# Transformer block with retention, convolution mixing and expert-choice mixture of experts

A Trainium2 kernel in Tile, and a series of changes to it. Each change is traced through the code, then its result is given.

The first part normalises and modulates the tokens, runs four retention heads and four convolution groups as matmuls on operands split into high and low F32R parts, and projects the result with `wo_mm`. The second part routes 512 tokens to 16 experts, gathers 64 tokens per expert with one-hot matmuls, runs the gated feed-forward and adds the weighted results into `acc`. Weights arrive through a queue of `Piece` objects: `pump` takes a slot from `free`, SP issues the load, and `done` returns the slot unless it is in `held`. PE does the matmuls into PSUM banks, ACT and DVE evacuate them, and POOL does SBUF-only work. Python generators interleave the instruction order, and Tile makes the waits and grants the slots.

## The inputs

The reference program's inputs, by name, type and shape:

~~~text
x: float32 [1, 512, 1024]
c: float32 [1, 1024]
ctx: float32 [1, 256, 1024]
c_ctx: float32 [1024]
w_ada: float32 [1, 1024, 6144]
b_ada: float32 [1, 6144]
pre_mix_g: float32 [1, 1024]
post_mix_g: float32 [1, 1024]
pre_ffn_g: float32 [1, 1024]
post_ffn_g: float32 [1, 1024]
w_in: float32 [1, 1024, 3584]
conv_w: float32 [1, 3, 512]
conv_b: float32 [1, 512]
ret_decay_logit: float32 [1, 2, 4]
ret_norm_g: float32 [1, 512]
w_out: float32 [1, 1024, 1024]
w_router: float32 [1, 1024, 16]
b_router: float32 [1, 16]
w_gate: float32 [1, 16, 1024, 2048]
w_up: float32 [1, 16, 1024, 2048]
w_down: float32 [1, 16, 2048, 1024]
~~~

## The kernel

This version passes the check below. Parts that the changes do not touch are left out, as marked.

~~~python
from collections import deque
from contextlib import ExitStack
import numpy as np
import concourse.bass as bass
import concourse.tile as tile
from concourse import mybir
from concourse._compat import with_exitstack
F32 = mybir.dt.float32
F32R = mybir.dt.float32r
I32 = mybir.dt.int32
AF = mybir.ActivationFunctionType
ALU = mybir.AluOpType
AX = mybir.AxisListType
PSUM = bass.MemoryType.PSUM
D = 1024
N = 512
NB = N // 128
M = 256
MB = M // 128
KC = D // 128
H = 4
HD = 128
E = 16
CAP = 64
F = 2048
GW = 64
SLOTW = 2048
KSCALE = float(HD) ** -0.5
_COLS = {}
_NCOL = 0
# ... lines 31 to 36 left out
def block_kernel(ctx: ExitStack, tc: tile.TileContext, sm_d, crow_d, rope_d, x_d, ctx_d, ada_d, adat_d, wh_d, wc_d, wo_d,
                 wg_d, wu_d, wd_d, out_d):
    nc = tc.nc
    PE, ACT, DVE, POOL, SP = nc.tensor, nc.scalar, nc.vector, nc.gpsimd, nc.sync
    ctx.enter_context(tc.manual_schedule())
    mm = PE.matmul
    MUL, ADD, SUB = ALU.mult, ALU.add, ALU.subtract
    const = ctx.enter_context(tc.tile_pool(name="const", bufs=1))
    arena = ctx.enter_context(tc.tile_pool(name="arena", bufs=1))
    mix_sb, mix_ps = ExitStack(), ExitStack()
    tmpp = mix_sb.enter_context(tc.tile_pool(name="mixtmp", bufs=1))
    pp = mix_ps.enter_context(tc.tile_pool(name="mixps", bufs=1, space=PSUM))
    def slot(i, shape, dtype=F32, name=None):
        return arena.tile(shape, dtype, tag=f"slot{i}", name=name or f"slot{i}")
# ... lines 51 to 56 left out
    class Piece:
        def __init__(self, shape, srcs):
            self.shape, self.srcs, self.t, self.i, self.ready = shape, srcs, None, None, 1e9
        def load(self):
            self.i = i = free.popleft()
            self.t = moe_slots[i](self.shape) if i in moe_slots else slot(i, self.shape)
            for sel, src in self.srcs:
                SP.dma_start(out=self.t if sel is None else self.t[:, sel], in_=src)
            queued[0] = max(queued[0], clock[0]) + 2.9
            self.ready = queued[0] + 3.0
        def done(self):
            if self.i not in held:
                free.append(self.i)
                pump()
    class Direct:
        def __init__(self, out, src):
            self.out, self.src = out, src
        def load(self):
            SP.dma_start(out=self.out, in_=self.src)
    def pump():
        while pending and (free or isinstance(pending[0], Direct)):
            pending.popleft().load()
    def queue(shape, srcs):
        p = Piece(shape, srcs)
        pending.append(p)
        return p
    ada = {}
    whead = [[None, None] for _ in range(H)]
    wconv = [[None, None] for _ in range(H)]
    def q_ada(i):
        ada[i] = [queue([128, 4, 512], [(None, ada_d[i, :, 4 * h:4 * h + 4])]) for h in range(2)]
    def q_head(g, hs=(0, 1)):
        for h in hs:
            whead[g][h] = queue([128, 4, 512], [(None, wh_d[g, :, 4 * h:4 * h + 4])])
    def q_conv(g, hs=(0, 1)):
        for h in hs:
            wconv[g][h] = queue([128, 4, 384], [(None, wc_d[g, :, 4 * h:4 * h + 4])])
    sm = const.tile([128, _NCOL], F32, name="sm")
    rope = tmpp.tile([128, 6, 192], F32, name="rope")
    crow = tmpp.tile([128, D], F32, name="crow")
    xs0 = [slot(11, [128, 2, D], name="x01"), slot(12, [128, 2, D], name="x23")]
    cxt = slot(13, [128, 2, D], name="ctxraw")
    pending.append(Direct(sm, sm_d))
    for b in range(NB):
        pending.append(Direct(xs0[b // 2][:, b % 2], x_d[b * 128:(b + 1) * 128]))
    q_ada(0)
    q_conv(0, (0,))
# ... lines 104 to 109 left out
    for b in range(MB):
        pending.append(Direct(cxt[:, b], ctx_d[b * 128:(b + 1) * 128]))
    pending.append(Direct(rope, rope_d))
    pending.append(Direct(crow, crow_d))
    def q_order(names):
        for nm in names.split():
            kind, g, h = nm[0], int(nm[1:-1]), "ab".index(nm[-1])
            if kind == "a":
                ada.setdefault(g, [None, None])[h] = queue([128, 2, D], [(None, adat_d[g - 4, :, 2 * h:2 * h + 2])])
            else:
                (q_head if kind == "h" else q_conv)(g, (h,))
    q_order("h1a a4a a4b h1b a5a a5b c1a a6a c1b a6b h2a a7a h2b a7b a8a a8b c2a a9a c2b h3a a9b a10a h3b a10b a11a a11b "
            "c3a c3b")
    wo_rows = [4, 5, 6, 0, 1, 2, 3, 7]
    wout = [queue([128, 2, D], [(s, wo_d[128 * wo_rows[2 * j + s]:128 * wo_rows[2 * j + s] + 128]) for s in range(2)])
            for j in range(4)]
    wgate, wup, wdown = [], [], []
    for e in range(E):
        wgate.append([queue([128, F], [(None, wg_d[e, 128 * k:128 * k + 128])]) for k in range(8)])
        wup.append([queue([128, F], [(None, wu_d[e, 128 * k:128 * k + 128])]) for k in range(8)])
        if e < E - 1:
            wdown.append([queue([128, 2, D], [(None, wd_d[e, 256 * k:256 * k + 256].rearrange("(c p) d -> p c d", c=2))])
                          for k in range(8)])
        else:
            def src(r, n, k):
                return wd_d[e, r:r + 128 * n, 512 * (k // 4):512 * (k // 4) + 512].rearrange("(c p) d -> p c d", c=n)
            wdown.append([queue([128, 4, 512], [(None, src(512 * (k % 4), 4, k))]) for k in range(7)])
            wdown[e].append(queue([128, 4, 512], [(slice(c, c + 1), src(1536 + 128 * c, 1, 7)) for c in range(4)]))
    free.extend([6, 7, 8, 9, 10, 14])
    pump()
    def col(name):
        a, b = _COLS[name]
        return sm[:, a:b]
    ident = col("ident")
    wr = col("w_r").rearrange("p (k e) -> p k e", k=KC)
    def bank(shape=(128, 512)):
        return pp.tile(list(shape), F32, tag="m", name="m", bufs=3)
    hcount = [0]
    def hbank(i=None, shape=(128, 512)):
        if i is None:
            i = hcount[0] % 4
            hcount[0] += 1
        return pp.tile(list(shape), F32, tag=f"h{i}", name=f"h{i}")
    mhalf = const.tile([128, 8], F32, name="mhalf")
    DVE.memset(mhalf, -0.5)
    def rsqrt(out, ms, eps, ms2=None):
        if ms2 is None:
            DVE.tensor_scalar(out, ms, eps, None, op0=ADD)
        else:
            DVE.tensor_scalar(out, ms, ms2, eps, op0=ADD, op1=ADD)
        POOL.tensor_tensor(out, out, mhalf[:, :out.shape[1]], op=ALU.pow)
    crep = const.tile([128, KC, 32], F32, name="crep")
    for s, nm in ((0, "c"), (1, "cc")):
        ACT.activation(crep[:, :, 16 * s:16 * s + 16], col(nm).unsqueeze(2).to_broadcast([128, KC, 16]), AF.Silu)
    b1 = const.tile([128, 8], F32, name="b1")
    DVE.tensor_scalar(b1, col("b_ada")[:, 8:16], 1.0, None, op0=ADD)
    lg = const.tile([128, 8], F32, name="lg")
    lgn = const.tile([128, 8], F32, name="lgn")
    lgo = const.tile([128, 8], F32, name="lgo")
    def decay_logs():
        lt = tmpp.tile([128, 4, 8], F32, tag="yn", name="lt")
# ... lines 171 to 187 left out
    def decay_tables(h):
        dl = tmpp.tile([128, 896], F32, tag="dl", name="dl")
        dc = tmpp.tile([128, 640], F32, tag="dc", name="dc")
        rel = tmpp.tile([128, 896], F32, tag="rtmp", name="rel")
# ... lines 192 to 203 left out
    msx = const.tile([128, 8], F32, name="msx")
    rsx = const.tile([128, 8], F32, name="rsx")
    def row_norm(blocks, c0):
        n = len(blocks)
        junk = tmpp.tile([128, D], F32, tag="rtmp", name="junk")
        for b, t in enumerate(blocks):
            ACT.activation(junk, t, AF.Square, scale=1.0 / 32.0, accum_out=msx[:, c0 + b:c0 + b + 1])
        rsqrt(rsx[:, c0:c0 + n], msx[:, c0:c0 + n], 1e-6)
        for b, t in enumerate(blocks):
            DVE.tensor_scalar(t, t, rsx[:, c0 + b:c0 + b + 1], None, op0=MUL)
    sc1 = const.tile([128, KC, 2], F32, name="sc1")
    sh1 = const.tile([128, KC, 2], F32, name="sh1")
    def small_bank():
        return pp.tile([128, 512], F32, tag="hc", name="sb")
    def ada_slice(i):
# ... lines 219 to 226 left out
        sb = tmpp.tile([128, 128], F32, tag="yn", name="adasb")
# ... lines 228 to 232 left out
        def bc(a):
            return a[:, k].unsqueeze(2).to_broadcast([128, 2, 2])
# ... lines 235 to 239 left out
        for k in (2 * i, 2 * i + 1):
# ... lines 241 to 243 left out
            t = tmpp.tile([128, N], F32, tag=("cu", "cy")[k % 2], name="t")
# ... lines 245 to 253 left out
    mods = const.tile([128, 4, KC], F32, name="mods")
# ... lines 255 to 272 left out
    def split_mod(t, ps, hi, lo, k, s):
        DVE.tensor_scalar(t, ps, sc1[:, k, s:s + 1], sh1[:, k, s:s + 1], op0=MUL, op1=ADD)
        ACT.activation(hi, ps, AF.Identity, scale=sc1[:, k, s:s + 1], bias=sh1[:, k, s:s + 1])
        return lambda: DVE.tensor_tensor(lo, t, hi.bitcast(F32), SUB)
    def c_chunks(i, ps):
        for j, k in enumerate((2 * i, 2 * i + 1)):
            for b in range(MB):
                PE.transpose(ps[:, 256 * j + 128 * b:256 * j + 128 * b + 128], cxt[:, b, 128 * k:128 * k + 128], ident)
        t = tmpp.tile([128, 2, M], F32, tag=("rtmp", "yn")[i % 2], name="t")
        s = [split_mod(t[:, j], ps[:, 256 * j:256 * j + 256], hch[:, 2 * i + j], hcl[:, 2 * i + j], 2 * i + j, 1)
             for j in range(2)]
        return lambda: [lo() for lo in s]
# ... lines 285 to 292 left out
    def w_fill():
        while wseq and len(wdone) < ahead[0] and wseq[0][0][wseq[0][1] // 4].t is not None:
            g, k, at, width = wseq.pop(0)
            raw = g[k // 4].t[:, k % 4, at:at + width]
            hi = tmpp.tile([128, 512], F32R, tag="whi", name="whi", bufs=3)[:, :width]
            lo = tmpp.tile([128, 512], F32R, tag="wlo", name="wlo", bufs=3)[:, :width]
            ACT.copy(hi, raw)
            POOL.tensor_tensor(lo, raw, hi.bitcast(F32), SUB)
            if k % 4 == 3 and not (g is whead[0] and at == 0):
                g[k // 4].done()
            wdone.append((hi, lo))
    def w_next():
        w_fill()
        return wdone.popleft()
    head_data = {}
    def ctx_mm(pc, k, hi, lo):
        ch, cl = hch[:, k], hcl[:, k]
        for b in range(MB):
            s = slice(128 * b, 128 * b + 128)
            mm(pc[:, b], ch[:, s], hi, start=(k == 0 and b == 0), stop=False, skip_group_check=True)
            mm(pc[:, b], cl[:, s], hi, start=False, stop=False, skip_group_check=True)
            mm(pc[:, b], ch[:, s], lo, start=False, stop=(k == KC - 1 and b == 1), skip_group_check=True)
    def head_steps(g, first=(0, 1, 2, 3), later_ctx=False):
        ph = [hbank(b) for b in range(NB)]
        if not later_ctx:
            pc = pp.tile([128, MB, 256], F32, tag="hc", name="pc")
# ... lines 319 to 330 left out
        if later_ctx:
            pc = pp.tile([128, MB, 256], F32, tag="hc", name="pc")
            for k in range(KC):
                ctx_mm(pc, k, *w_next())
        qkv = tmpp.tile([128, NB, 384], F32, tag="qkv", name="qkv")
        gate = tmpp.tile([128, NB, 128], F32, tag="gate", name="gate", bufs=2)
        kv = tmpp.tile([128, MB, 256], F32, tag="kv", name="kv")
        rt = tmpp.tile([128, NB, 2, 128], F32, tag="rtmp", name="rt")
        v = [tmpp.tile([128, 6, 128], F32R, tag=f"v{s}", name="v") for s in range(2)]
        for b in range(NB):
            ACT.copy(qkv[:, b], ph[b][:, 0:384])
            ACT.activation(gate[:, b], ph[b][:, 384:512], AF.Silu)
        ACT.copy(kv, pc)
        cos, sin = rope[:, :, 0:64], rope[:, :, 64:192]
        for b in range(NB):
            qk = qkv[:, b, 0:256].rearrange("p (z h e) -> p z h e", z=2, h=2)
            sn = sin[:, 2 + b].rearrange("p (h e) -> p h e", h=2).unsqueeze(1).to_broadcast([128, 2, 2, 64])
            DVE.tensor_tensor(rt[:, b].rearrange("p z (h e) -> p z h e", h=2), qk[:, :, ::-1], sn, MUL)
            qk = qkv[:, b, 0:256].rearrange("p (a e) -> p a e", a=4)
            DVE.tensor_tensor(qk, qk, cos[:, 2 + b].unsqueeze(1).to_broadcast([128, 4, 64]), MUL)
        qk = qkv[:, :, 0:256]
        DVE.tensor_tensor(qk, qk, rt.rearrange("p b z e -> p b (z e)"), ADD)
        ACT.copy(v[0][:, 2:6], qkv[:, :, 256:384])
        k4 = kv[:, :, 0:128].rearrange("p b (h e) -> p b h e", h=2)
        r4 = rt[:, 0:2, 0].rearrange("p b (h e) -> p b h e", h=2)
        DVE.tensor_tensor(r4, k4[:, :, ::-1], sin[:, 0:2].rearrange("p b (h e) -> p b h e", h=2), MUL)
        DVE.tensor_tensor(k4, k4, cos[:, 0:2].unsqueeze(2).to_broadcast([128, 2, 2, 64]), MUL)
        DVE.tensor_tensor(k4, k4, r4, ADD)
        ACT.copy(v[0][:, 0:2], kv[:, :, 128:256])
        DVE.tensor_tensor(v[1][:, 2:6], qkv[:, :, 256:384], v[0][:, 2:6].bitcast(F32), SUB)
        DVE.tensor_tensor(v[1][:, 0:2], kv[:, :, 128:256], v[0][:, 0:2].bitcast(F32), SUB)
        head_data[g] = (qkv, gate, kv, v)
        yield
    mixt = {}
    def split_out(t, dst, g):
        DVE.tensor_tensor(dst[1][:, g], t, dst[0][:, g].bitcast(F32), SUB)
    warm = mhalf[:, 7:8]
    def retention(h):
# ... lines 369 to 371 left out
        qt = [tmpp.tile([128, N], F32R, tag=f"qt{s}", name="qt") for s in range(2)]
        kt = [tmpp.tile([128, 6, 128], F32R, tag=f"kt{s}", name="kt") for s in range(2)]
# ... lines 374 to 388 left out
        def scores(j):
# ... lines 390 to 393 left out
            hi = tmpp.tile([128, N], F32R, tag="shi", name="shi", bufs=2)
            lo = tmpp.tile([128, N], F32R, tag="slo", name="slo", bufs=2)
            t = tmpp.tile([128, N], F32, tag="sf", name="sf")
# ... lines 397 to 401 left out
        def values(j, start, stop):
            hi, lo = sc[j]
            mm(py, v[0][:, j], hi, start=start, stop=False)
            mm(py, v[1][:, j], hi, start=False, stop=False)
            mm(py, v[0][:, j], lo, start=False, stop=stop)
# ... lines 407 to 417 left out
        yt = tmpp.tile([128, N], F32, tag="yt", name="yt")
# ... lines 419 to 424 left out
        st = tmpp.tile([128, NB, 6], F32, tag="bst", name="bst")
        mv = tmpp.tile([128, NB, 2], F32, tag="bmv", name="bmv")
        rs = tmpp.tile([128, NB], F32, tag="brs", name="brs")
# ... lines 428 to 433 left out
        yn = tmpp.tile([128, NB, 128], F32, tag="yn", name="yn")
# ... lines 435 to 445 left out
        t = tmpp.tile([128, N], F32, tag="yt", name="rt32")
# ... lines 447 to 450 left out
    def conv_steps(g, between=None):
        ps = [bank() if g == 0 else hbank(t) for t in range(3)]
        for k in range(KC):
            hi, lo = w_next()
            xh, xl = hxh[k // 4][:, k % 4], hxl[k // 4][:, k % 4]
            for t in range(3):
                s = slice(128 * t, 128 * t + 128)
                mm(ps[t], hi[:, s], xh, start=(k == 0), stop=False)
                mm(ps[t], hi[:, s], xl, start=False, stop=False)
                mm(ps[t], lo[:, s], xh, start=False, stop=(k == KC - 1))
            if k < KC - 1:
                yield
        u = tmpp.tile([128, N], F32, tag="cu", name="cu")
        y = tmpp.tile([128, N], F32, tag="cy", name="cy")
        cb = tmpp.tile([128, N], F32, tag="cb", name="cb")
        ACT.copy(u, ps[0])
        ACT.copy(y, ps[1])
        ACT.copy(cb, ps[2])
        cw = col("conv_w")
        def product():
            DVE.tensor_tensor(u, u, y, MUL)
        def taps():
            ACT.activation(y, u, AF.Identity, scale=cw[:, 4 + g:5 + g], bias=col("conv_b")[:, g:g + 1])
            ur, yr = u.rearrange("p (r w) -> p r w", w=GW), y.rearrange("p (r w) -> p r w", w=GW)
            DVE.scalar_tensor_tensor(yr[:, :, 1:], ur[:, :, :-1], cw[:, g:g + 1], yr[:, :, 1:], op0=MUL, op1=ADD)
            DVE.scalar_tensor_tensor(yr[:, :, :-1], ur[:, :, 1:], cw[:, 8 + g:9 + g], yr[:, :, :-1], op0=MUL, op1=ADD)
            DVE.tensor_tensor(y, y, cb, MUL)
        def split():
            ACT.copy(mixt["c"][0][:, g], y)
            split_out(y, mixt["c"], g)
        if g == 0:
            yield
        later.extend((product, taps, split))
        yield
    later = deque()
    def step(us):
        clock[0] += us
        if later:
            later.popleft()()
        elif ar_next and ar_next[0].ready <= clock[0]:
            next(ar, None)
    zero = tmpp.tile([128, 512], F32, tag="yt", name="zero")
# ... lines 493 to 530 left out
    step(2.5)
    if 14 in free:
        free.remove(14)
        free.append(14)
    held.update((13, 14))
    free.append(13)
    pump()
    next(h0)
    step(2.5)
    r = retention(0)
    for h in range(3):
        for i, _ in enumerate(head_steps(h + 1, (3, 0, 1, 2) if h else (0, 1, 2, 3))):
            for _ in range((1, 1, 2, 2, 2, 2, 2, 0)[i]):
                next(r)
            if h == 0 and i == 2:
                next(c0)
            step(3.2)
        if h == 0:
            mixt["r"] = (slot(13, [128, H, N], F32R, name="rhi"), slot(14, [128, H, N], F32R, name="rlo"))
        if h < 2:
            for i, _ in enumerate(conv_steps(h + 1)):
                if i >= 1:
                    next(r, None)
                step(2.6)
            r = retention(h + 1)
    held.clear()
    held.update((9, 10))
    wo = [(slot(a, [128, 2, D], F32R, name="wohi"), slot(b, [128, 2, D], F32R, name="wolo")) for a, b in ((4, 5),)]
    def wo_slots(a, b):
        wo.append((slot(a, [128, 2, D], F32R, name="wohi"), slot(b, [128, 2, D], F32R, name="wolo")))
    def wo_split(j, s, eng):
        t = wout[j].t[:, s]
        ACT.copy(wo[j][0][:, s], t)
        eng.tensor_tensor(wo[j][1][:, s], t, wo[j][0][:, s].bitcast(F32), SUB)
        if s == 1:
            wout[j].done()
    def wo_mm(dst, b, i, hf):
        row = wo_rows[i]
        src = mixt["c"] if row < 4 else mixt["r"]
        s = slice(128 * b, 128 * b + 128)
        ah, al = src[0][:, row % 4, s], src[1][:, row % 4, s]
        c = slice(512 * hf, 512 * hf + 512)
        wh, wl = wo[i // 2][0][:, i % 2, c], wo[i // 2][1][:, i % 2, c]
        mm(dst, ah, wh, start=(i == 0), stop=False)
        mm(dst, ah, wl, start=False, stop=False)
        mm(dst, al, wh, start=False, stop=(i == 7))
    v1 = const.tile([128, KC], F32, name="v1")
    v2 = const.tile([128, KC], F32, name="v2")
    s2 = const.tile([128, KC], F32, name="s2")
    rb = const.tile([128, E], F32, name="rb")
    vbc = const.tile([128, D], F32, tag="vbc", name="vbc")
    sh2 = mods[:, 1]
    def router_bias():
        ps = bank()
        for k in range(KC):
            mm(ps[:, 0:E], sh2[:, k:k + 1].to_broadcast([128, 128]), wr[:, k], start=(k == 0), stop=(k == KC - 1))
        DVE.tensor_tensor(rb, ps[:, 0:E], col("b_r"), ADD)
    def gate_rows_1():
        for hf in range(2):
            ps = bank()
            for k in range(4):
                mm(ps[:, 128 * k:128 * k + 128], v1[:, 4 * hf + k:4 * hf + k + 1].to_broadcast([128, 128]), ident,
                   start=True, stop=True)
            ACT.copy(vbc[:, 512 * hf:512 * hf + 512], ps)
    last = r
    r = retention(3)
    for i, _ in enumerate(conv_steps(3)):
        if i == 1:
# ... lines 599 to 607 left out
        if i == 4:
            router_bias()
        step(2.6)
        if i in (2, 3):
            wo_split(0, i - 2, POOL)
# ... lines 613 to 619 left out
    for i in range(8):
# ... lines 621 to 624 left out
        if i in (0, 2):
            for s in range(2):
                wo_split(i // 2 + 2, s, POOL)
        step(2.6)
        if i == 0:
            DVE.tensor_tensor(v1, mods[:, 0], col("post_mix"), MUL)
        if i == 4:
            gate_rows_1()
            DVE.tensor_tensor(v2, mods[:, 3], col("post_ffn"), MUL)
            DVE.scalar_tensor_tensor(s2, mods[:, 2], 1.0, col("pre_ffn"), op0=ADD, op1=MUL)
        if i == 5:
            for _ in r:
                pass
    mix_sb.close()
    moe = ctx.enter_context(tc.tile_pool(name="moe", bufs=1, reuse_waits="tile"))
    xp = moe.tile([128, NB, D], F32, name="xp")
    for b in range(NB):
        SP.dma_start(out=xp[:, b], in_=x_d[128 * b:128 * b + 128])
    for i in ("a0", "a1", "zx", "b0", "b1"):
        moe_slots[i] = lambda shape, i=i: moe.tile(shape, F32, tag=i, name=i)
    held.clear()
    held.update(("a0", "a1", "zx"))
    free.extend(["b0", "b1", "a0", "a1", "zx"])
    pump()
    wr2 = moe.tile([128, KC, 32], F32, tag="pg", name="wr2")
    POOL.memset(wr2, 0.0)
    DVE.tensor_tensor(wr2[:, :, 0:E], wr, s2.unsqueeze(2).to_broadcast([128, KC, E]), MUL)
    ms = const.tile([128, NB, 4], F32, name="ms")
    rs1 = const.tile([128, NB], F32, name="rs1")
    rs2 = const.tile([128, NB], F32, name="rs2")
    aff = const.tile([128, NB, E], F32, name="aff")
    rows = moe.tile([E, 2, N], F32, tag="pt", name="rows")
    affT, work = rows[:, 0], rows[:, 1]
    hs = [slice(0, 512), slice(512, 1024)]
    mvt = {}
    pm = {0: po[0:2], 1: po[2:4]}
    def square(src, out):
        sq = moe.tile([128, 512], F32, tag="eq", name="sq")
        ACT.activation(sq, src, AF.Square, scale=1.0 / 32.0, accum_out=out)
    def post_half(b, hf):
        if hf == 0:
            mvt[b] = moe.tile([128, D], F32, tag="ht", name="mv")
        p = pm[b][hf]
        square(p, ms[:, b, hf:hf + 1])
        DVE.tensor_tensor(mvt[b][:, hs[hf]], p, vbc[:, hs[hf]], MUL)
    def post(b):
        rsqrt(rs1[:, b:b + 1], ms[:, b, 0:1], 1e-6, ms[:, b, 1:2])
        post_sum(b)
    def post_sum(b):
        for hf in range(2):
            x = xp[:, b, hs[hf]]
            DVE.scalar_tensor_tensor(x, mvt[b][:, hs[hf]], rs1[:, b:b + 1], x, op0=MUL, op1=ADD)
            square(x, ms[:, b, 2 + hf:3 + hf])
        rsqrt(rs2[:, b:b + 1], ms[:, b, 2:3], 1e-6, ms[:, b, 3:4])
    def turned(src, tag, eng, alloc=hbank):
        xt = moe.tile([128, KC, 128], F32, tag=tag, name="xt")
        for hf in range(2):
            ps = alloc(shape=(128, 4, 128))
            for k in range(4):
                kk = 4 * hf + k
                PE.transpose(ps[:, k], src[:, 128 * kk:128 * kk + 128], ident)
            if eng[hf] is ACT:
                ACT.copy(xt[:, 4 * hf:4 * hf + 4], ps)
            else:
                DVE.tensor_copy(xt[:, 4 * hf:4 * hf + 4], ps)
        return xt
    def logits(xt, alloc=hbank):
        ps = alloc()
        for r in range(2):
            for g in range(4):
                k = 4 * r + g
                mm(ps[32 * g:32 * g + 32, 0:128], wr2[:, k], xt[:, k], start=(r == 0), stop=(r == 1),
                   tile_position=(0, 32 * g), skip_group_check=True)
        lp = moe.tile([128, 128], F32, tag="lp", name="lp", bufs=2)
        ACT.copy(lp, ps[:, 0:128])
        yield
        o = ps[:, 128:128 + E]
        mm(o, lp, col("sel"), start=True, stop=True, skip_group_check=True)
        yield o
    def softmax(b, o):
        lo = moe.tile([128, E], F32, tag="lo", name="lo", bufs=2)
        st = moe.tile([128, 4], F32, tag="st", name="st", bufs=2)
        DVE.scalar_tensor_tensor(lo, o, rs2[:, b:b + 1], rb, op0=MUL, op1=ADD)
        DVE.tensor_reduce(st[:, 0:1], lo, axis=AX.X, op=ALU.max, negate=True)
        ACT.activation(lo, lo, AF.Exp, bias=st[:, 0:1], accum_out=st[:, 1:2])
        DVE.reciprocal(st[:, 2:3], st[:, 1:2])
        DVE.tensor_scalar(aff[:, b], lo, st[:, 2:3], None, op0=MUL)
    def route(b):
        xt = turned(xp[:, b], "hv", (DVE, ACT))
        yield
        g = logits(xt)
        next(g)
        yield
        softmax(b, next(g))
        yield
    def to_rows(bs):
        ps = hbank()
        for j, b in enumerate(bs):
            PE.transpose(ps[0:E, 128 * j:128 * j + 128], aff[:, b], ident)
        ACT.copy(affT[:, 128 * bs[0]:128 * bs[-1] + 128], ps[0:E, 0:128 * len(bs)])
    def chain(*gens):
        for g in gens:
            yield from g
# ... lines 728 to 732 left out
    pm[3] = [bank(), pp.tile([128, 512], F32, tag="hc", name="pm3")]
    def both(a, b):
        for _ in a:
            yield
            next(b)
            yield
    rt01 = both(route(0), route(1))
    n = 0
    for b, part in ((2, (0, 1)), (3, (0, 1)), (2, range(2, 8)), (3, range(2, 8))):
        for i in part:
            for hf in range(2):
                wo_mm(pm[b][hf], b, i, hf)
                n += 1
                if n % 2 == 0 and (8 <= n <= 20 or n == 30):
                    next(rt01, None)
                if i == 7 and b == 2:
                    post_half(b, hf)
            if b == 3 and i % 2 == 1:
                free.extend([(4, 5), (0, 2), (1, 3), (9, 10)][i // 2])
                pump()
        if b == 2 and i == 7:
            post(2)
            rt01 = chain(rt01, route(2))
    free.extend([11, 12, 13, 14])
    pump()
    mvt[3] = moe.tile([128, D], F32, tag="ht", name="mv")
    for h in range(2):
        DVE.tensor_tensor(mvt[3][:, hs[h]], pm[3][h], vbc[:, hs[h]], MUL)
        square(pm[3][1 - h], ms[:, 3, 1 - h:2 - h])
    rsqrt(rs1[:, 3:4], ms[:, 3, 0:1], 1e-6, ms[:, 3, 1:2])
    next(rt01)
    xa = turned(xp[:, 3], "xs", (DVE, ACT), bank)
    xb = turned(mvt[3], "hv", (ACT, ACT))
    post_sum(3)
    ga, gb = logits(xb), logits(xa, bank)
    for _ in range(2):
        ob, oa = next(ga), next(gb)
    for _ in rt01:
        pass
    to_rows((0, 1, 2))
    la = moe.tile([128, E], F32, name="la")
    DVE.tensor_copy(la, oa)
    DVE.scalar_tensor_tensor(la, ob, rs1[:, 3:4], la, op0=MUL, op1=ADD)
    softmax(3, la)
    to_rows((3,))
    v2b = const.tile([128, D], F32, tag="vbc", name="vbc")
    def gate_rows():
        for hf in range(2):
            ps = hbank()
            for k in range(4):
                mm(ps[:, 128 * k:128 * k + 128], v2[:, 4 * hf + k:4 * hf + k + 1].to_broadcast([128, 128]), ident,
                   start=True, stop=True)
            ACT.copy(v2b[:, 512 * hf:512 * hf + 512], ps)
        ps = hbank()
        for _ in range(12):
            mm(ps, ident, v2b[:, 0:512], start=True, stop=True)
    mx = moe.tile([E, 8], F32, name="mx")
    cur = affT
    one16 = moe.tile([E, N], F32, tag="eq", name="one16")
    POOL.memset(one16, 1.0)
    gate_rows()
    for i in range(CAP // 8):
        DVE.max(out=mx, in_=cur)
        DVE.match_replace(out=work, in_to_replace=mx, in_values=cur, imm_value=-1.0)
        cur = work
    msk = moe.tile([E, N], F32, tag="ht", name="msk")
    DVE.tensor_scalar(msk, work, 0.0, None, op0=ALU.is_lt)
    DVE.tensor_tensor_scan(work, one16, msk, 0.0, MUL, ADD)
    idx = const.tile([128, NB, E], F32, name="idx")
    rsm = const.tile([128, NB, E], F32, name="rsm")
    for src, dst in ((msk, rsm), (work, idx)):
        ps = hbank(shape=(128, NB, E))
        for b in range(NB):
            PE.transpose(ps[:, b], src[:, 128 * b:128 * b + 128], ident[0:E, 0:E])
        DVE.tensor_copy(dst, ps)
    ps = hbank()
    for _ in range(2):
        mm(ps, ident, v2b[:, 0:512], start=True, stop=True)
    POOL.tensor_tensor(aff, aff, rsm, MUL)
    DVE.tensor_tensor(rsm, rsm, rs2.unsqueeze(2).to_broadcast([128, NB, E]), MUL)
    mix_ps.close()
    mp = ctx.enter_context(tc.tile_pool(name="moeps", bufs=1, space=PSUM, reuse_waits="tile"))
    def mbank(shape=(128, 512)):
        return mp.tile(list(shape), F32, tag="b", name="b", bufs=8)
    iota = col("slot")
    LAST = E // 2 - 1
    zx = []
    def z_and_xs():
        t = moe.tile([128, 2, 1024], F32, tag="zx", name="zx")
        zx.extend((t[:, 0].rearrange("p (a c) -> p a c", a=2), t[:, 1].rearrange("p (a c) -> p a c", a=KC)))
    class Pair:
        def __init__(self, p):
            self.p = p
            self.gathered = set()
            e = 2 * p
            self.eq = moe.tile([128, NB, 2, CAP], F32, tag="eq", name="eq")
            self.pg = moe.tile([128, NB, 4, CAP], F32, tag="pg", name="pg")
            for b in range(NB):
                for o in range(2):
                    c = e + o
                    (POOL if p == 0 and b == 3 else DVE).tensor_scalar(self.eq[:, b, o], iota, idx[:, b, c:c + 1], rsm[:, b, c:c + 1], op0=ALU.is_equal, op1=MUL)
            order = ((0, 0), (1, 1), (2, 0)) if p < LAST else ((0, 0), (1, 0), (2, 1), (3, 1))
            for b in range(NB):
                for at, o in order:
                    c = e + o
                    POOL.tensor_scalar(self.pg[:, b, at], iota, idx[:, b, c:c + 1], aff[:, b, c:c + 1],
                                       op0=ALU.is_equal, op1=MUL)
            if p % 2:
                if not zx:
                    z_and_xs()
                self.xs = zx[1]
            else:
                self.xs = moe.tile([128, KC, 128], F32, tag="xs", name="xs")
        def gather(self, kk):
            n = 1 if self.p == 0 else 4
            if kk % n == 0:
                self.ps = mbank()
            self.gathered.add(kk)
            i = self.ps[:, 128 * (kk % 4):128 * (kk % 4) + 128]
            for b in range(NB):
                mm(i, xp[:, b, 128 * kk:128 * kk + 128], self.eq[:, b].rearrange("p a c -> p (a c)"),
                   start=(b == 0), stop=(b == NB - 1))
            if kk % n == n - 1:
                for k in range(kk - n + 1, kk + 1):
                    o, i = self.xs[:, k], self.ps[:, 128 * (k % 4):128 * (k % 4) + 128]
                    if k % 2:
                        ACT.activation(o, i, AF.Identity, scale=s2[:, k:k + 1], bias=sh2[:, k:k + 1])
                    else:
                        DVE.tensor_scalar(o, i, s2[:, k:k + 1], sh2[:, k:k + 1], op0=MUL, op1=ADD)
        def back(self):
            self.pt = moe.tile([128, 2, N], F32, tag="pt", name="pt")
            for o in range(2):
                ps = mbank()
                a = 2 * o if self.p == LAST else o
                for b in range(NB):
                    PE.transpose(ps[:, 128 * b:128 * b + 128], self.pg[:, b, a:a + 2].rearrange("p a c -> p (a c)"), ident)
                ACT.copy(self.pt[:, o], ps)
    acc = []
    def add(b, hf, ps):
        a = acc[b // 2][:, b % 2, hs[hf]]
        DVE.tensor_tensor(a, a, ps, ADD)
    def combine(pr, z):
        if pr.p == 0:
            acc.extend(moe.tile([128, 2, D], F32, tag=f"a{i}", name="acc") for i in range(2))
        for b in range(NB):
            for hf in range(2):
                ps = mbank()
                mm(ps, pr.pt[:, hf, 128 * b:128 * b + 128], z[:, hf], start=True, stop=True)
                if pr.p == 0:
                    DVE.tensor_copy(acc[b // 2][:, b % 2, hs[hf]], ps)
                else:
                    add(b, hf, ps)
    def single(pr, z):
        for b in range(NB):
            for hf in range(2):
                ps = mbank()
                q = slice(64 * hf, 64 * hf + 64)
                mm(ps, pr.pt[q, 0, 128 * b:128 * b + 128], z[q, 0], start=True, stop=True, tile_position=(64 * hf, 0))
                add(b, hf, ps)
    def expert(e, pr, nxt):
        odd = e % 2
        ws = (wgate[e], wup[e])
        gu = [[mbank(), mbank()] for _ in ws]
        order = [(m, k) for m in range(2) for k in range(8)]
        if e == 0:
            order = [q for q in order if ws[q[0]][q[1]].i not in held] + [q for q in order if ws[q[0]][q[1]].i in held]
        left = [[k for m, k in order if m == 0], [k for m, k in order if m == 1]]
        for n, (m, k) in enumerate(order):
            if e == 0:
                want = [q[1] for q in order[:n + 2]]
                for kk in want:
                    if kk not in pr.gathered:
                        pr.gather(kk)
            w = ws[m][k]
            for i in range(2):
                for hf in range(2):
                    mm(gu[m][i][64 * hf:64 * hf + 64], pr.xs[:, k, 64 * odd:64 * odd + 64],
                       w.t[:, 512 * (2 * i + hf):512 * (2 * i + hf) + 512], start=(k == left[m][0]), stop=(k == left[m][-1]),
                       tile_position=(0, 64 * hf), skip_group_check=True)
            w.done()
            if nxt is not None and m:
                nxt.gather(k)
        hv = moe.tile([128, 2, 512], F32, tag="hv", name="hv")
        ht = moe.tile([128, 8, 128], F32, tag="ht", name="ht")
        for i in range(2):
            ACT.activation(hv[:, i], gu[0][i], AF.Silu)
            DVE.tensor_tensor(hv[:, i], hv[:, i], gu[1][i], MUL)
        if not odd:
            pr.back()
        for i in range(2):
            ps = mbank()
            for j in range(4):
                PE.transpose(ps[:, 128 * j:128 * j + 128], hv[:, i, 128 * j:128 * j + 128], ident)
            if i:
                ACT.copy(ht[:, 4:8].rearrange("p a c -> p (a c)"), ps)
            else:
                DVE.tensor_copy(ht[:, 0:4].rearrange("p a c -> p (a c)"), ps)
        def lhs(fc):
            nb, j = fc // 4, fc % 4
            return ht[:, (nb // 2) * 4 + j, 64 * (nb % 2):64 * (nb % 2) + 64]
        return lhs
    def down(e, lhs, z, swap):
        ps = mbank()
        for k in range(8):
            for c in range(2):
                fc = 2 * k + c
                for hf in range(2):
                    dh = hf ^ swap
                    mm(ps[64 * hf:64 * hf + 64], lhs(fc), wdown[e][k].t[:, c, 512 * dh:512 * dh + 512],
                       start=(fc == 0), stop=(fc == 15), tile_position=(0, 64 * hf), skip_group_check=True)
            wdown[e][k].done()
        return ps
    def down_last(e, lhs, dh, between):
        ps = mbank()
        for k in range(4):
            for c in range(4):
                fc = 4 * k + c
                hf = c % 2
                mm(ps[64 * hf:64 * hf + 64], lhs(fc), wdown[e][4 * dh + k].t[:, c],
                   start=(fc < 2), stop=(fc >= 14), tile_position=(0, 64 * hf), skip_group_check=True)
                if (k, c) in between:
                    next(between[k, c])
            wdown[e][4 * dh + k].done()
        return ps
# ... lines 957 to 978 left out
    def last_back(ps, b, first):
        mm(ps, pr.pt[:, 1, 128 * b:128 * b + 128], z, start=first, stop=True, skip_group_check=True)
    pq = [mbank() for _ in range(NB)]
    def sums():
        for b in range(NB):
            mm(pq[b], ident, acc[b // 2][:, b % 2, hs[1]], start=True, stop=False, skip_group_check=True)
            yield
    def first_half():
        bk = [mbank(), mbank()]
        for b in range(NB):
            last_back(bk[b % 2], b, True)
            add(b, 0, bk[b % 2])
            a = acc[b // 2][:, b % 2, hs[0]]
            sq = moe.tile([128, 512], F32, tag="eq", name="sq")
            ACT.activation(sq, a, AF.Square, scale=1.0 / 32.0, accum_out=ms[:, b, 0:1])
            POOL.tensor_tensor(a, a, v2b[:, hs[0]], MUL)
            yield
    sm_it = sums()
    ps = down_last(E - 1, lhs, 0, {(k, 3): sm_it for k in range(4)})
    z = zx[0][:, 0]
    ACT.copy(z, ps)
    fh = first_half()
    ps = down_last(E - 1, lhs, 1, {(0, 3): fh, (1, 1): fh, (1, 3): fh, (2, 1): fh})
    z = zx[0][:, 1]
    DVE.tensor_copy(z, ps)
    def finish(b):
        for h in range(2):
            a, x = acc[b // 2][:, b % 2, hs[h]], xp[:, b, hs[h]]
            if h:
                DVE.scalar_tensor_tensor(a, a, rs1[:, b:b + 1], x, op0=MUL, op1=ADD)
            else:
                ACT.mul(a, a, rs1[:, b:b + 1])
                POOL.tensor_tensor(a, a, x, ADD)
            SP.dma_start(out=out_d[128 * b:128 * b + 128, hs[h]], in_=a)
    for b in range(NB):
        last_back(pq[b], b, False)
        sq = moe.tile([128, 512], F32, tag="eq", name="sq")
        ACT.activation(sq, pq[b], AF.Square, scale=1.0 / 32.0, accum_out=ms[:, b, 1:2])
        DVE.tensor_tensor(acc[b // 2][:, b % 2, hs[1]], pq[b], v2b[:, hs[1]], MUL)
        rsqrt(rs1[:, b:b + 1], ms[:, b, 0:1], 1e-6, ms[:, b, 1:2])
# ... lines 1019 to 1021 left out
_INS = ["sm", "crow", "rope", "x", "ctx", "w_ada", "w_adat", "w_head", "w_conv", "w_out", "w_gate", "w_up", "w_down"]
_OUTS = [((1, N, D), "float32")]
def _layout(a):
    f = np.float32
    def cols(v, n):
        return np.asarray(v, f).reshape(n, 128).T
    def rep(v):
        return np.broadcast_to(np.asarray(v, f).reshape(1, -1), (128, np.asarray(v).size))
    w_r = np.asarray(a["w_router"], f)[0].reshape(KC, 128, E).transpose(1, 0, 2).reshape(128, KC * E)
    sm = np.concatenate([
# ... lines 1032 to 1034 left out
        rep(np.arange(1, CAP + 1, dtype=f)), np.tile(np.eye(32, E, dtype=f), (4, 1))], axis=1)
# ... lines 1036 to 1047 left out
    def group(parts, i):
        w = np.concatenate([t[:, 128 * i:128 * i + 128] for t in parts], 1)
        return w.reshape(KC, 128, w.shape[1]).transpose(1, 0, 2)
# ... lines 1051 to 1055 left out
def kernel(**inputs):
# ... lines 1057 to 1064 left out
    for name in _INS:
        a = _np.ascontiguousarray(laid[name])
        arrays[f"in_{name}_dram"] = a
        args.append(nc.dram_tensor(f"in_{name}_dram", a.shape, _mybir.dt.from_np(a.dtype), kind="ExternalInput").ap())
    for i, (shape, dtype) in enumerate(_OUTS):
        dt = _mybir.dt.from_np(_np.dtype(dtype))
        args.append(nc.dram_tensor(f"out_{i}_dram", shape, dt, kind="ExternalOutput").ap())
# ... lines 1072 to 1078 left out
~~~

## The check

Each version is built for the chip and then run in the instruction-level simulator with its race detector on. The run must end, and the outputs must be finite and agree with the reference within bounds. A version can fail by a data race (a PSUM bank conflict among them), a semaphore race, a deadlock, NaN or inf, wrong values, a read of memory that it has not written, or a refusal by the build. The simulator fills memory that was never written with NaN and refuses most reads of bytes that still belong to an earlier tile. Tile gives a tile its slot at its first write; tiles of one tag take their slots in the order in which the code first writes them, while other ready work may be reordered; a deadlock over slots is found when the kernel is built.

## Change 1, to the kernel above

~~~diff
--- before.py
+++ after.py
@@ -94,6 +94,12 @@
     sm = const.tile([128, _NCOL], F32, name="sm")
     rope = tmpp.tile([128, 6, 192], F32, name="rope")
     crow = tmpp.tile([128, D], F32, name="crow")
+    for tag, width, bufs in (("rtmp", 1024, 1), ("qkv", 1536, 1), ("kv", 512, 1), ("whi", 512, 3), ("wlo", 512, 3),
+                             ("kt0", 768, 1), ("kt1", 768, 1), ("qt0", 512, 1), ("qt1", 512, 1), ("dl", 896, 1),
+                             ("dc", 640, 1), ("v0", 768, 1), ("v1", 768, 1), ("shi", 512, 2), ("slo", 512, 2),
+                             ("sf", 512, 1), ("cu", 512, 1), ("cy", 512, 1), ("cb", 512, 1), ("gate", 512, 2)):
+        for _ in range(bufs):
+            tmpp.tile([128, width], F32, tag=tag, name=tag, bufs=bufs)
     xs0 = [slot(11, [128, 2, D], name="x01"), slot(12, [128, 2, D], name="x23")]
     cxt = slot(13, [128, 2, D], name="ctxraw")
     pending.append(Direct(sm, sm_d))
@@ -128,8 +134,12 @@
         wgate.append([queue([128, F], [(None, wg_d[e, 128 * k:128 * k + 128])]) for k in range(8)])
         wup.append([queue([128, F], [(None, wu_d[e, 128 * k:128 * k + 128])]) for k in range(8)])
         if e < E - 1:
+            if e == 0:
+                late = pending.pop()
             wdown.append([queue([128, 2, D], [(None, wd_d[e, 256 * k:256 * k + 256].rearrange("(c p) d -> p c d", c=2))])
                           for k in range(8)])
+            if e == 0:
+                pending.insert(len(pending) - 7, late)
         else:
             def src(r, n, k):
                 return wd_d[e, r:r + 128 * n, 512 * (k // 4):512 * (k // 4) + 512].rearrange("(c p) d -> p c d", c=n)
~~~

The change creates tiles of twenty `tmpp` tags near the start of the kernel without writing them, and queues expert 0's last `wup` piece behind its first `wdown` piece. Two things are to be checked: whether the unwritten tiles leave every slot of their tags free for the later tiles that are written, and whether `wup[0][7]` still gets a slot and its load before `expert` reads it.

The added loop calls `tmpp.tile(...)` 27 times and writes none of the results. Tile gives a tile its slot at its first write, so these 27 hold no slot, and no reader touches them. A tag is as large as its widest tile: `rtmp` already has `junk` with 1024 words, `qkv` has 4 × 384 = 1536, `kt0` has 6 × 128 = 768, `dl` has 896, and each `bufs` equals that of the later tiles. The pool keeps its size and its slots.

`pending.pop()` returns `wup[0][7]`, since no `pump()` stands between. Inserting at `len(pending) - 7` puts it behind `wdown[0][0]`, so it is expert piece 17 instead of 16. Before the first `expert`, the slots 6, 7, 8, the five `moe` tags, the eight `wo` slots and 11 to 14 have been handed to `pump`: 20 in all. Piece 17 falls on slot 11, so `t` is set and its load is issued. That slot enters `free` after the last `wo_mm` has been issued, so its load waits only on earlier instructions, and Tile orders the load before the matmuls.

Verdict: it passes the check.

Result: the version passed the check.

## Change 2, to the kernel above

~~~diff
--- before.py
+++ after.py
@@ -761,10 +761,10 @@
         square(pm[3][1 - h], ms[:, 3, 1 - h:2 - h])
     rsqrt(rs1[:, 3:4], ms[:, 3, 0:1], 1e-6, ms[:, 3, 1:2])
     next(rt01)
-    xa = turned(xp[:, 3], "xs", (DVE, ACT), bank)
+    xa = turned(xp[:, 3], "xs", (DVE, ACT))
     xb = turned(mvt[3], "hv", (ACT, ACT))
     post_sum(3)
-    ga, gb = logits(xb), logits(xa, bank)
+    ga, gb = logits(xb), logits(xa)
     for _ in range(2):
         ob, oa = next(ga), next(gb)
     for _ in rt01:
~~~

The change takes the PSUM banks for block 3's `turned` and `logits` calls on `xp` from `hbank` instead of `bank`. Two things are to be checked: whether the bank that `route(2)` holds for its logits is finished with before `hbank()` hands out its tag again, and whether the banks behind `oa` and `ob` keep their values until `la` has been formed.

`turned` calls `alloc` twice and `logits` once, and `hbank()` deals `h0` to `h3` in turn, one buffer each. Counting the printed calls, `turned` for blocks 0 and 1 takes `h0` to `h3`, their logits `h0` and `h1`, `turned` in `route(2)` takes `h2` and `h3`, and `next(rt01)` gives block 2's logits `h0`. That generator then rests at its first `yield`. Its `mm(o, lp, col("sel"), ...)` and the read of `o` in `softmax` are issued only by `for _ in rt01`.

Now `xa` takes `h1` and `h2`, and `xb` takes `h3` and `h0`. The `PE.transpose` calls for the second half of `xb` need `h0`. Its single slot is freed by the `softmax` read of `o`; `o` needs the `sel` matmul; that matmul stands behind the transposes on PE. Under `tc.manual_schedule()` PE issues its instructions in the order written, so the circle closes.

The banks of `ob` and `oa` would be `h1` and `h2`, with `h3` next for `to_rows`, so they would last until `la`. PE never gets there.

Verdict: it deadlocks.

Result: the version deadlocked.

~~~text
DeadlockException: Deadlock detected!
Tile h0_2996 (needed by I-2997, InstMatmult from kernel.py::685) is waiting for a slot of tag 'h0' (without tag= or offset=, a tile's tag is its name) of pool 'mixps' (bufs=1); all of that tag's slots are held by h0_2965.
Tile slot7_3174 (needed by I-3175, InstDMACopy from kernel.py::64) is waiting for a slot of tag 'slot7' (without tag= or offset=, a tile's tag is its name) of pool 'arena' (bufs=1); all of that tag's slots are held by slot7_2377.
If the tiles on a line above must be live at the same time, raise bufs= for their tag or give some of them another tag.
  line 1073, in kernel: with _tile.TileContext(nc) as tc:
~~~

## Change 3, to the kernel above

This one passes the check and is taken as given; a later change starts from it.

~~~diff
--- before.py
+++ after.py
@@ -592,6 +592,22 @@
                 mm(ps[:, 128 * k:128 * k + 128], v1[:, 4 * hf + k:4 * hf + k + 1].to_broadcast([128, 128]), ident,
                    start=True, stop=True)
             ACT.copy(vbc[:, 512 * hf:512 * hf + 512], ps)
+    def open_moe():
+        mix_sb.close()
+        moe = ctx.enter_context(tc.tile_pool(name="moe", bufs=1, reuse_waits="tile"))
+        xp = moe.tile([128, NB, D], F32, name="xp")
+        for b in range(NB):
+            SP.dma_start(out=xp[:, b], in_=x_d[128 * b:128 * b + 128])
+        for i in ("a0", "a1", "zx", "b0", "b1", "hh"):
+            moe_slots[i] = lambda shape, i=i: moe.tile(shape, F32, tag=i, name=i)
+        held.clear()
+        held.update(("a0", "a1", "zx", "hh"))
+        free.extend(["b0", "b1", "a0", "a1", "zx"])
+        pump()
+        wr2 = moe.tile([128, KC, 32], F32, tag="pg", name="wr2")
+        POOL.memset(wr2, 0.0)
+        DVE.tensor_tensor(wr2[:, :, 0:E], wr, s2.unsqueeze(2).to_broadcast([128, KC, E]), MUL)
+        return moe, xp, wr2
     last = r
     r = retention(3)
     for i, _ in enumerate(conv_steps(3)):
@@ -635,20 +651,10 @@
         if i == 5:
             for _ in r:
                 pass
-    mix_sb.close()
-    moe = ctx.enter_context(tc.tile_pool(name="moe", bufs=1, reuse_waits="tile"))
-    xp = moe.tile([128, NB, D], F32, name="xp")
-    for b in range(NB):
-        SP.dma_start(out=xp[:, b], in_=x_d[128 * b:128 * b + 128])
-    for i in ("a0", "a1", "zx", "b0", "b1"):
-        moe_slots[i] = lambda shape, i=i: moe.tile(shape, F32, tag=i, name=i)
-    held.clear()
-    held.update(("a0", "a1", "zx"))
-    free.extend(["b0", "b1", "a0", "a1", "zx"])
-    pump()
-    wr2 = moe.tile([128, KC, 32], F32, tag="pg", name="wr2")
-    POOL.memset(wr2, 0.0)
-    DVE.tensor_tensor(wr2[:, :, 0:E], wr, s2.unsqueeze(2).to_broadcast([128, KC, E]), MUL)
+            moe, xp, wr2 = open_moe()
+            wout[2].done()
+            wout[3].done()
+    pm = {0: po[0:2], 1: po[2:4]}
     ms = const.tile([128, NB, 4], F32, name="ms")
     rs1 = const.tile([128, NB], F32, name="rs1")
     rs2 = const.tile([128, NB], F32, name="rs2")
~~~

## Change 4, on top of change 3

~~~diff
--- before.py
+++ after.py
@@ -128,8 +128,12 @@
         wgate.append([queue([128, F], [(None, wg_d[e, 128 * k:128 * k + 128])]) for k in range(8)])
         wup.append([queue([128, F], [(None, wu_d[e, 128 * k:128 * k + 128])]) for k in range(8)])
         if e < E - 1:
+            if e == 0:
+                late = pending.pop()
             wdown.append([queue([128, 2, D], [(None, wd_d[e, 256 * k:256 * k + 256].rearrange("(c p) d -> p c d", c=2))])
                           for k in range(8)])
+            if e == 0:
+                pending.insert(len(pending) - 7, late)
         else:
             def src(r, n, k):
                 return wd_d[e, r:r + 128 * n, 512 * (k // 4):512 * (k // 4) + 512].rearrange("(c p) d -> p c d", c=n)
@@ -483,8 +487,10 @@
         later.extend((product, taps, split))
         yield
     later = deque()
-    def step(us):
+    def step(us, busy=False):
         clock[0] += us
+        if busy:
+            return
         if later:
             later.popleft()()
         elif ar_next and ar_next[0].ready <= clock[0]:
@@ -544,7 +550,7 @@
                 next(r)
             if h == 0 and i == 2:
                 next(c0)
-            step(3.2)
+            step(3.2, i == 1)
         if h == 0:
             mixt["r"] = (slot(13, [128, H, N], F32R, name="rhi"), slot(14, [128, H, N], F32R, name="rlo"))
         if h < 2:
@@ -562,7 +568,7 @@
         t = wout[j].t[:, s]
         ACT.copy(wo[j][0][:, s], t)
         eng.tensor_tensor(wo[j][1][:, s], t, wo[j][0][:, s].bitcast(F32), SUB)
-        if s == 1:
+        if s == 1 and j < 3:
             wout[j].done()
     def wo_mm(dst, b, i, hf):
         row = wo_rows[i]
@@ -652,7 +658,6 @@
             for _ in r:
                 pass
             moe, xp, wr2 = open_moe()
-            wout[2].done()
             wout[3].done()
     pm = {0: po[0:2], 1: po[2:4]}
     ms = const.tile([128, NB, 4], F32, name="ms")
@@ -663,13 +668,12 @@
     affT, work = rows[:, 0], rows[:, 1]
     hs = [slice(0, 512), slice(512, 1024)]
     mvt = {}
-    pm = {0: po[0:2], 1: po[2:4]}
+    hh = moe.tile([128, 2, D], F32, tag="hh", name="hh")
     def square(src, out):
         sq = moe.tile([128, 512], F32, tag="eq", name="sq")
         ACT.activation(sq, src, AF.Square, scale=1.0 / 32.0, accum_out=out)
     def post_half(b, hf):
-        if hf == 0:
-            mvt[b] = moe.tile([128, D], F32, tag="ht", name="mv")
+        mvt[b] = hh[:, 0]
         p = pm[b][hf]
         square(p, ms[:, b, hf:hf + 1])
         DVE.tensor_tensor(mvt[b][:, hs[hf]], p, vbc[:, hs[hf]], MUL)
@@ -683,7 +687,10 @@
             square(x, ms[:, b, 2 + hf:3 + hf])
         rsqrt(rs2[:, b:b + 1], ms[:, b, 2:3], 1e-6, ms[:, b, 3:4])
     def turned(src, tag, eng, alloc=hbank):
-        xt = moe.tile([128, KC, 128], F32, tag=tag, name="xt")
+        if tag == "hh":
+            xt = hh[:, 1].rearrange("p (k c) -> p k c", k=KC)
+        else:
+            xt = moe.tile([128, KC, 128], F32, tag=tag, name="xt")
         for hf in range(2):
             ps = alloc(shape=(128, 4, 128))
             for k in range(4):
@@ -716,7 +723,7 @@
         DVE.reciprocal(st[:, 2:3], st[:, 1:2])
         DVE.tensor_scalar(aff[:, b], lo, st[:, 2:3], None, op0=MUL)
     def route(b):
-        xt = turned(xp[:, b], "hv", (DVE, ACT))
+        xt = turned(xp[:, b], "hh", (DVE, ACT))
         yield
         g = logits(xt)
         next(g)
@@ -759,16 +766,14 @@
         if b == 2 and i == 7:
             post(2)
             rt01 = chain(rt01, route(2))
-    free.extend([11, 12, 13, 14])
-    pump()
-    mvt[3] = moe.tile([128, D], F32, tag="ht", name="mv")
+    mvt[3] = hh[:, 0]
     for h in range(2):
         DVE.tensor_tensor(mvt[3][:, hs[h]], pm[3][h], vbc[:, hs[h]], MUL)
         square(pm[3][1 - h], ms[:, 3, 1 - h:2 - h])
     rsqrt(rs1[:, 3:4], ms[:, 3, 0:1], 1e-6, ms[:, 3, 1:2])
     next(rt01)
     xa = turned(xp[:, 3], "xs", (DVE, ACT), bank)
-    xb = turned(mvt[3], "hv", (ACT, ACT))
+    xb = turned(mvt[3], "hh", (ACT, ACT))
     post_sum(3)
     ga, gb = logits(xb), logits(xa, bank)
     for _ in range(2):
@@ -776,6 +781,8 @@
     for _ in rt01:
         pass
     to_rows((0, 1, 2))
+    free.extend(["hh", 11, 12, 13, 14])
+    pump()
     la = moe.tile([128, E], F32, name="la")
     DVE.tensor_copy(la, oa)
     DVE.scalar_tensor_tensor(la, ob, rs1[:, 3:4], la, op0=MUL, op1=ADD)
@@ -801,7 +808,7 @@
         DVE.max(out=mx, in_=cur)
         DVE.match_replace(out=work, in_to_replace=mx, in_values=cur, imm_value=-1.0)
         cur = work
-    msk = moe.tile([E, N], F32, tag="ht", name="msk")
+    msk = moe.tile([E, N], F32, tag="xs", name="msk")
     DVE.tensor_scalar(msk, work, 0.0, None, op0=ALU.is_lt)
     DVE.tensor_tensor_scan(work, one16, msk, 0.0, MUL, ADD)
     idx = const.tile([128, NB, E], F32, name="idx")
@@ -822,7 +829,7 @@
         return mp.tile(list(shape), F32, tag="b", name="b", bufs=8)
     iota = col("slot")
     LAST = E // 2 - 1
-    zx = []
+    zx, hht = [], []
     def z_and_xs():
         t = moe.tile([128, 2, 1024], F32, tag="zx", name="zx")
         zx.extend((t[:, 0].rearrange("p (a c) -> p a c", a=2), t[:, 1].rearrange("p (a c) -> p a c", a=KC)))
@@ -918,8 +925,10 @@
             w.done()
             if nxt is not None and m:
                 nxt.gather(k)
-        hv = moe.tile([128, 2, 512], F32, tag="hv", name="hv")
-        ht = moe.tile([128, 8, 128], F32, tag="ht", name="ht")
+        if not hht:
+            t = moe.tile([128, 2, 1024], F32, tag="hh", name="hh")
+            hht.extend((t[:, 0].rearrange("p (a c) -> p a c", a=2), t[:, 1].rearrange("p (a c) -> p a c", a=8)))
+        hv, ht = hht
         for i in range(2):
             ACT.activation(hv[:, i], gu[0][i], AF.Silu)
             DVE.tensor_tensor(hv[:, i], hv[:, i], gu[1][i], MUL)
@@ -1008,9 +1017,9 @@
     z = zx[0][:, 1]
     DVE.tensor_copy(z, ps)
     def finish(b):
-        for h in range(2):
+        for h in (1, 0):
             a, x = acc[b // 2][:, b % 2, hs[h]], xp[:, b, hs[h]]
-            if h:
+            if h or b in (0, NB - 1):
                 DVE.scalar_tensor_tensor(a, a, rs1[:, b:b + 1], x, op0=MUL, op1=ADD)
             else:
                 ACT.mul(a, a, rs1[:, b:b + 1])
~~~

The change puts `mvt`, the turned blocks other than `xa`, one weight piece and the experts' `hv` and `ht` into a shared `hh` slot, and reorders some loads, slot releases and final steps. Two things are to be checked: whether each block's data in `hh` is read before the next block overwrites it, and whether the piece loaded into `hh` has its last read before `expert` first writes `hv`.

`turned(..., "hh", ...)` no longer makes a tile; it returns a view of the one `hh[:, 1]` for every block. `both(route(0), route(1))` alternates the two generators. At `n == 8` `route(0)` turns block 0 into `hh[:, 1]`; at `n == 10` `route(1)` turns block 1 into the same bytes; only at `n == 12` does `route(0)` call `logits(xt)`. In the version it starts from, each call made its own tile of tag `hv`, and the second waited for the first's release. Here there is one tile, and Tile orders accesses as written, so the matmuls wait for block 1's copies and then read them.

Block 0 therefore gets block 1's products, scaled by `rs2` of block 0. `aff[:, 0]` is wrong, and with it the expert choice and the weights for rows 0 to 127 of the output.

The weight piece in `hh` is in order: sixteen slots precede it, so it is `wup[0][7]`. `expert` 0 reads it in its matmul loop, and the new `hh` tile, first written through `hv` after that loop, waits for its release.

Verdict: it gives wrong values.

Result: the version gave wrong values.

~~~text
output 0 (1, 512, 1024): relative error 5.297e-01 (under 2e-2 is asked for); farthest at (0, 97, 279): -13.206584930419922 for 3.016303539276123
~~~

## Change 5, to the kernel above

~~~diff
--- before.py
+++ after.py
@@ -562,7 +562,7 @@
         t = wout[j].t[:, s]
         ACT.copy(wo[j][0][:, s], t)
         eng.tensor_tensor(wo[j][1][:, s], t, wo[j][0][:, s].bitcast(F32), SUB)
-        if s == 1:
+        if s == 1 and j < 3:
             wout[j].done()
     def wo_mm(dst, b, i, hf):
         row = wo_rows[i]
@@ -592,6 +592,22 @@
                 mm(ps[:, 128 * k:128 * k + 128], v1[:, 4 * hf + k:4 * hf + k + 1].to_broadcast([128, 128]), ident,
                    start=True, stop=True)
             ACT.copy(vbc[:, 512 * hf:512 * hf + 512], ps)
+    def open_moe():
+        mix_sb.close()
+        moe = ctx.enter_context(tc.tile_pool(name="moe", bufs=1, reuse_waits="tile"))
+        xp = moe.tile([128, NB, D], F32, name="xp")
+        for b in range(NB):
+            SP.dma_start(out=xp[:, b], in_=x_d[128 * b:128 * b + 128])
+        for i in ("a0", "a1", "zx", "b0", "b1", "hh"):
+            moe_slots[i] = lambda shape, i=i: moe.tile(shape, F32, tag=i, name=i)
+        held.clear()
+        held.update(("a0", "a1", "zx", "hh"))
+        free.extend(["b0", "b1", "a0", "a1", "zx"])
+        pump()
+        wr2 = moe.tile([128, KC, 32], F32, tag="pg", name="wr2")
+        POOL.memset(wr2, 0.0)
+        DVE.tensor_tensor(wr2[:, :, 0:E], wr, s2.unsqueeze(2).to_broadcast([128, KC, E]), MUL)
+        return moe, xp, wr2
     last = r
     r = retention(3)
     for i, _ in enumerate(conv_steps(3)):
~~~

The change stops `wo_split` from calling `done()` on `wout[3]` and adds a function `open_moe` that no printed line calls. Two things are to be checked: whether the slots remaining in `free` let every queued piece load before its reader is issued, and whether the pieces that land in `a0`, `a1` and `zx` are finished before `acc` and `z_and_xs` take those tags.

`wo_split(3, ...)` was the only printed caller of `wout[3].done()`. If that slot is 9 or 10 it was in `held`, so `done()` did not return it anyway; otherwise one slot leaves circulation, which leaves 19 of the 20 (15 arena slots and five `moe` tags). Expert 0 needs 16 pieces at its start, and 19 are loaded. Its 16 `done()` calls return 13 slots, all but the three held, so 32 pieces have been loaded, which covers the eight of `wdown[0]` and the eight of `wgate[1]`. From there every `done()` loads the next piece in queue order. A slot enters `free` only after its last reader has been issued, so each load waits only on earlier instructions.

`a0`, `a1` and `zx` are appended behind `b0` and `b1`. With two of the slots 6, 7, 8 ahead, they take pieces 5 to 7, `wgate[0][4]` to `wgate[0][6]`; with three ahead, pieces 6 to 8. All belong to expert 0, whose `order` puts held pieces last but still inside its loop. The tiles of `acc` and `z_and_xs` are new tiles of those tags, so their first writes wait for these reads.

Verdict: it passes the check.

Result: the version passed the check.

## Change 6, to the kernel above

~~~diff
--- before.py
+++ after.py
@@ -827,10 +827,9 @@
             e = 2 * p
             self.eq = moe.tile([128, NB, 2, CAP], F32, tag="eq", name="eq")
             self.pg = moe.tile([128, NB, 4, CAP], F32, tag="pg", name="pg")
-            for b in range(NB):
-                for o in range(2):
-                    c = e + o
-                    (POOL if p == 0 and b == 3 else DVE).tensor_scalar(self.eq[:, b, o], iota, idx[:, b, c:c + 1], rsm[:, b, c:c + 1], op0=ALU.is_equal, op1=MUL)
+            for b, o in [(b, o) for o in range(2) for b in range(NB)]:
+                c = e + o
+                DVE.tensor_scalar(self.eq[:, b, o], iota, idx[:, b, c:c + 1], rsm[:, b, c:c + 1], op0=ALU.is_equal, op1=MUL)
             order = ((0, 0), (1, 1), (2, 0)) if p < LAST else ((0, 0), (1, 0), (2, 1), (3, 1))
             for b in range(NB):
                 for at, o in order:
@@ -843,11 +842,20 @@
                 self.xs = zx[1]
             else:
                 self.xs = moe.tile([128, KC, 128], F32, tag="xs", name="xs")
+        def gather_one(self, kk, o):
+            self.gathered.add((kk, o))
+            ps = mbank()[:, 0:64]
+            for b in range(NB):
+                mm(ps, xp[:, b, 128 * kk:128 * kk + 128], self.eq[:, b, o], start=(b == 0), stop=(b == NB - 1))
+            i, o = ps, self.xs[:, kk, 64 * o:64 * o + 64]
+            if kk % 2:
+                ACT.activation(o, i, AF.Identity, scale=s2[:, kk:kk + 1], bias=sh2[:, kk:kk + 1])
+            else:
+                DVE.tensor_scalar(o, i, s2[:, kk:kk + 1], sh2[:, kk:kk + 1], op0=MUL, op1=ADD)
         def gather(self, kk):
-            n = 1 if self.p == 0 else 4
+            n = 4
             if kk % n == 0:
                 self.ps = mbank()
-            self.gathered.add(kk)
             i = self.ps[:, 128 * (kk % 4):128 * (kk % 4) + 128]
             for b in range(NB):
                 mm(i, xp[:, b, 128 * kk:128 * kk + 128], self.eq[:, b].rearrange("p a c -> p (a c)"),
@@ -901,8 +909,8 @@
             if e == 0:
                 want = [q[1] for q in order[:n + 2]]
                 for kk in want:
-                    if kk not in pr.gathered:
-                        pr.gather(kk)
+                    if (kk, 0) not in pr.gathered:
+                        pr.gather_one(kk, 0)
             w = ws[m][k]
             for i in range(2):
                 for hf in range(2):
~~~

The change builds all of `eq` on DVE, ordered by expert, and has expert 0 gather its tokens one expert at a time through the new `gather_one`. Two things are to be checked: whether the banks `gather_one` takes from `mbank()` can always be granted while `gu` holds its four, and whether both 64-column halves of pair 0's `xs` are written before experts 0 and 1 read them.

Tag `b` has eight banks, and `gu` takes four in `expert`. Each `gather_one` call takes one more, fills it with four matmuls, and ACT or DVE reads it once into `xs`. Besides its bank, that reader needs only `s2`, `sh2` and the slot of `xs`, nothing PE issues later, so the four remaining banks keep coming back. All eight slices of `eq` are also written, in another order and all on DVE.

`gather_one(kk, 0)` is the only form called, and it writes `self.xs[:, kk, 64 * o:64 * o + 64]` with `o` equal to 0, columns 0 to 63. Before, `gather` wrote all 128 columns of pair 0 in that loop; the changed loop no longer calls it for this pair, and nothing else printed writes columns 64 to 127. Expert 0 reads columns 0 to 63 and is served. Expert 1 has `odd` equal to 1 and reads `pr.xs[:, k, 64 * odd:64 * odd + 64]`.

Those bytes were last written as the `xt` tile that `turned(xp[:, 3], "xs", ...)` made under the same tag `xs`. They still belong to it, so the read is refused; a chip would feed expert 1 stale values of block 3.

Verdict: it reads memory that it has not written, or goes out of bounds.

Result: the version read memory that it had not written, or went out of bounds.

~~~text
RuntimeError: Attempt to read data for sbuf tensor xs_3153 (id: 488) accessed memory that's potentially conflicting with
  - xt_2976 (line 680, id: 469)
~~~
